# A change to a kernel

A Trainium2 kernel in raw Bass. Each change is traced through the code before it is run; then its result is given, and at the end why.

## The inputs

From the reference program:

~~~python
D_MODEL = 1024
BATCH = 1
SEQ = 256
DEPTH = 2
D_MIX = D_MODEL
GROUP_W = D_MIX // 4
ROPE_THETA = 500000.0
NORM_EPS = 1e-6
Q_BLOCK = 128
NEG = -1e30
FORCE = 1e4
F32 = jnp.float32
MLA_HEADS = 4
MLA_NOPE = 64
MLA_ROPE = 32
MLA_V = GROUP_W // MLA_HEADS
MLA_Q_RANK = 192
MLA_KV_RANK = 128
NSA_HEADS = 4
NSA_HD = GROUP_W // NSA_HEADS
NSA_ROT = NSA_HD // 4
CMP_STRIDE = 16
CMP_LEN = 2 * CMP_STRIDE
SEL_LEN = 64
SEL_TOPN = 16
WINDOW = 512
LRU_W = GROUP_W
LRU_BLOCKS = 4
LRU_BW = LRU_W // LRU_BLOCKS
LRU_C = 8.0
CONV_W = 4
SSD_HEADS = 4
SSD_HD = GROUP_W // SSD_HEADS
SSD_GROUPS = 2
SSD_STATE = 128
SSD_CHUNK = 128
SSD_DI = SSD_HEADS * SSD_HD
SSD_XBC = SSD_DI + 2 * SSD_GROUPS * SSD_STATE
MLA_COLS = MLA_Q_RANK + MLA_KV_RANK + MLA_ROPE
NSA_COLS = NSA_HEADS * NSA_HD + 6 * NSA_HD + 3 * NSA_HEADS
LRU_COLS = 2 * LRU_W
SSD_COLS = SSD_DI + SSD_XBC + SSD_HEADS
IN_COLS = MLA_COLS + NSA_COLS + LRU_COLS + SSD_COLS
D_FF = 3584
N_EXPERTS = 8
TOP_K = 2
~~~

The reference program's inputs, by name, type and shape:

~~~text
x: float32 [1, 256, 1024]
positions: int32 [256]
norm_mix: float32 [2, 1024]
w_in: float32 [2, 1024, 2544]
mla_q_norm: float32 [2, 192]
mla_w_uq: float32 [2, 192, 384]
mla_kv_norm: float32 [2, 128]
mla_w_ukv: float32 [2, 128, 512]
nsa_cmp_pe: float32 [2, 2, 32, 64]
nsa_w_cmp: float32 [2, 2, 2048, 64]
lru_conv_w: float32 [2, 4, 256]
lru_conv_b: float32 [2, 256]
lru_w_gate: float32 [2, 2, 4, 64, 64]
lru_b_gate: float32 [2, 2, 256]
lru_lambda: float32 [2, 256]
ssd_conv_w: float32 [2, 4, 768]
ssd_conv_b: float32 [2, 768]
ssd_dt_bias: float32 [2, 4]
ssd_a_log: float32 [2, 4]
ssd_d: float32 [2, 4]
group_norm: float32 [2, 4, 256]
w_out: float32 [2, 1024, 1024]
norm_ffn: float32 [2, 1024]
ffn_w_gate: float32 [1, 1024, 3584]
ffn_w_up: float32 [1, 1024, 3584]
ffn_w_down: float32 [1, 3584, 1024]
moe_router: float32 [1, 1024, 8]
moe_w_gate: float32 [1, 8, 1024, 3584]
moe_w_up: float32 [1, 8, 1024, 3584]
moe_w_down: float32 [1, 8, 3584, 1024]
norm_final: float32 [1024]
~~~

## The kernel

This version passes the check below. Parts that the changes do not touch are left out, as marked.

~~~python
from contextlib import ExitStack
import numpy as np
import concourse.bass as bass
from concourse import mybir
F32 = mybir.dt.float32
F32R = mybir.dt.float32r
I32 = mybir.dt.int32
U32 = mybir.dt.uint32
ALU = mybir.AluOpType
ACT = mybir.ActivationFunctionType
AX = mybir.AxisListType
P = 128
# ... lines 13 to 15 left out
MLA_H, NOPE, ROPE, QR, KVR = 4, 64, 32, 192, 128
QK = NOPE + ROPE
HD, NROT, NH = 64, 16, 4
CSTRIDE, CLEN = 16, 32
SSD_H, SSD_G = 4, 2
GW = 256
RING = 7
SLOT = 2048
FC = 512
SPLIT = 3
W_OUT_ORDER = (2, 3, 0, 1)
def trunk(nc, x, positions, norm_mix, w_in, mla_q_norm, mla_w_uq, mla_kv_norm, mla_w_ukv, nsa_cmp_pe,
# ... lines 28 to 30 left out
    D = x.shape[2]
    S = x.shape[1]
    L = norm_mix.shape[0]
    TB = S // P
# ... lines 35 to 39 left out
    NC = S // CSTRIDE - 1
    O_NSA = QR + KVR + ROPE
# ... lines 42 to 51 left out
    MIX_SLOTS, FFN_SLOTS = 14, 6 * NCH
    assert MIX_SLOTS % RING == 0 and FFN_SLOTS % RING == 0
    BASE_MIX = [0, MIX_SLOTS + FFN_SLOTS]
# ... lines 55 to 58 left out
    with ctx:
        def sb(name, shape, dt=F32):
# ... lines 61 to 64 left out
        ident = sb("ident", [P, P])
# ... lines 66 to 73 left out
        prow = sb("prow", [P, L, P])
        par = sb("par", [P, L, P])
        w_uq = sb("w_uq", [96, 2, 384])
        w_ukv = sb("w_ukv", [P, 512])
        w_cmp = sb("w_cmp", [P, CLEN, HD])
        pe_row = sb("pe_row", [CLEN, L, P])
        pe_t = sb("pe_t", [P, L, CLEN])
        lru_w = sb("lru_w", [P, L, 2, 2, P])
        ssd_par = sb("ssd_par", [P, L, 3, SSD_H])
        neg_a = sb("neg_a", [P, L, SSD_H])
        lru_c = sb("lru_c", [P, L, 4])
        lru_t = sb("lru_t", [P, L, 6, 2])
        half_b = sb("half_b", [P, L, 4])
        router = sb("router", [P, KT, NE])
        gfin = sb("gfin", [P, D])
# ... lines 89 to 94 left out
        trig = sb("trig", [P, 2, TB, 16])
        xres = sb("xres", [P, TB, D])
        hn = sb("hn", [P, TB, D])
# ... lines 98 to 101 left out
        WORK = 24832
        work_at = -(-nc.sbuf_base // 32) * 32
        work = sb("work", [P, WORK])
        used = [0]
        def take(*shape):
            n = int(np.prod(shape))
            at = used[0]
            used[0] += n
            assert used[0] <= WORK, used
            v = work[:, at:at + n]
            if len(shape) > 1:
                names = " ".join("abcd"[:len(shape)])
                v = v.rearrange(f"p ({names}) -> p {names}", **dict(zip("bcd", shape[1:])))
            return v
        lraw = take(4, 3 + S)
        yd = work[:, 0:TB * GW].rearrange("p (t c) -> p t c", t=TB)
        xraw = take(6, 3 + S)
        yn = work[:, used[0] - 6 * (3 + S):used[0] - 6 * (3 + S) + 3 * TB * GW]\
            .rearrange("p (i t c) -> p i t c", i=3, t=TB)
        ffn_scratch = used[0]
        def parts(name, *shape):
            used[0] += -used[0] % 8
            t = nc.alloc_sbuf_tensor_at(name, [P] + list(shape), F32R, offset=work_at + 4 * used[0])
            used[0] += int(np.prod(shape))
            assert used[0] <= WORK, used
# ... lines 127 to 132 stand in the diff
        split_end = used[0]
        hidT_hi = parts("hidT_hi", 2, FT * P)
        hidT_lo = parts("hidT_lo", 2, FT * P)
        in_scratch = used[0]
        hT_hi = parts("hT_hi", KT, S)
        hT_lo = parts("hT_lo", KT, S)
        yT_hi, yT_lo = hT_hi, hT_lo
        dense_end = used[0]
# ... lines 141 to 170 stand in the diff
        ckvn = take(TB, KVR)
        rt = take(4, TB * 4 * 16)
        gates = take(TB, 3 * NH)
        dts = take(6, TB, SSD_H)
        ot = take(GW)
        assert used[0] <= in_scratch
        used[0] = in_scratch
        prob = take(2, 4, S)
        probT = take(2, 8 * P)
# ... lines 180 to 187 stand in the diff
        lth = hn[:, 0, :].rearrange("p (i t) -> p i t", i=4)
        lt1, lt2 = (hn[:, 1, i * 2 * S:(i + 1) * 2 * S].rearrange("p (i t) -> p i t", i=2) for i in range(2))
        lrstd = lt2[:, 0, :]
        la, ld, lb, lgate = (hT[:, 2 * i:2 * i + 2, :] for i in range(4))
        yT = hT
        used[0] = in_scratch
# ... lines 194 to 196 left out
        ysb = take(D)
        assert used[0] <= dense_end
        used[0] = dense_end
# ... lines 200 to 220 left out
        banks = [ctx.enter_context(nc.psum_tensor(f"bank{i}", [P, 512], F32)) for i in range(8)]
        slot_full = [sem(f"slot_full{i}") for i in range(RING)]
        x_in, prow_in, mixw_in, misc_in = sem("x_in"), sem("prow_in"), sem("mixw_in"), sem("misc_in")
# ... lines 224 to 226 left out
        for_dve, dve_took = sem("for_dve"), sem("dve_took")
        for_act, act_took = sem("for_act"), sem("act_took")
# ... lines 229 to 233 left out
        cn_ready, cT_ready = sem("cn_ready"), sem("cT_ready")
        qk_roped, nsa_roped, cin_ready, gate_th = sem("qk_roped"), sem("nsa_roped"), sem("cin_ready"), sem("gate_th")
        cmp_ready, exp_ready, masked = sem("cmp_ready"), sem("exp_ready"), sem("masked")
        o_ready, yn_ready, yT_ready = sem("o_ready"), sem("yn_ready"), sem("yT_ready")
        lru_conv, ssd_conv = sem("lru_conv"), sem("ssd_conv")
        lru_vec, lru_act, ssd_vec, ssd_act = sem("lru_vec"), sem("lru_act"), sem("ssd_vec"), sem("ssd_act")
        dec_ready = sem("dec_ready")
        hi_ready, lo_ready, units_used = sem("hi_ready"), sem("lo_ready"), sem("units_used")
# ... lines 242 to 252 left out
        PR, n = {}, 0
# ... lines 254 to 269 left out
        KV0 = O_NSA + NH * HD
# ... lines 271 to 287 left out
        mark = {}
        block = ctx.enter_context(nc.Block())
        @block.tensor
        def _(pe):
            gave = [0, 0]
            def bank(who):
                k = gave[who]
                gave[who] += 1
                if k >= 4:
                    pe.wait_ge((dve_took, act_took)[who], k - 3)
                return banks[4 * who + k % 4]
            given = [0, 0]
            def give(mm, who):
                given[who] += 1
                s = (for_dve, for_act)[who]
                filled_by[who].append((s, given[who]))
                mm.then_inc(s, 1)
# ... lines 305 to 329 left out
            def parts_of(u0, base, at, low):
                if low:
                    pe.wait_ge(lo_ready, u0 + (at + 1))
                else:
                    pe.wait_ge(hi_ready, u0 + (at + 1))
                return (w_lo if low else w_hi)[:, (base + at) % SPLIT, :]
            def ffn(n, base, x_hi, x_lo, u0, s0, more=None):
# ... lines 337 to 366 left out
                def turn_hid(c):
                    for i in range(n):
                        v = (c * n + i) % 2
                        pe.wait_ge(hid_ready, s0 + (c * n + i + 1))
                        for f in range(FT):
                            mm = pe.transpose(banks[2 + v][:, f * P:(f + 1) * P], hid[:, v, f * P:(f + 1) * P],
                                              ident[:, :])
                        mm.then_inc(hidT_done, 1)
                for c in range(NCH):
# ... lines 376 to 387 left out
                    if more is not None:
# ... lines 389 to 394 left out
                if n > 1:
                    turn_hid(NCH - 1)
                down(NCH - 1, 0)
                down(NCH - 1, 1)
# ... lines 399 to 404 stand in the diff
                        if first:
                            pe.wait_ge(hT_lo_ready, 8 * l + 2 * h + 2)
                        for low in (False, True):
                            w = parts_of(p, p, h, low).rearrange("p (k n) -> p k n", k=4)
                            for tb in range(TB):
                                t = slice(tb * P, (tb + 1) * P)
                                for k in range(4):
                                    mm = products3(b[tb][:, 0:n], hT_hi[:, 4 * h + k, t], hT_lo[:, 4 * h + k, t],
                                                   w[:, k, 0:n], h == 0 and k == 0, h == 1 and k == 3, low)
                                if h == 1 and low and tb == 0:
# ... lines 415 to 423 stand in the diff
                                for k in range(4):
                                    start, stop = h == 0 and k == 0, h == 1 and k == 3
                                    if z and i >= 2:
                                        t = slice((i - 2) * P, (i - 1) * P)
                                        mm = products3(b[i][:, 0:GW], hT_hi[:, 4 * h + k, t], hT_lo[:, 4 * h + k, t],
                                                       w[:, k, GW:2 * GW], start, stop, low)
                                        continue
                                    wk = w[:, k, i * P:(i + 1) * P]
                                    mm = pe.matmul(b[i][:, 0:S], wk, hT_hi[:, 4 * h + k, :],
                                                   start=start and not low, stop=stop and low)
                                    if not low:
                                        pe.matmul(b[i][:, 0:S], wk, hT_lo[:, 4 * h + k, :], start=False, stop=False)
                                if h == 1 and low and i < 3:
# ... lines 437 to 473 stand in the diff
                    for i in range(2):
                        c0 = O_NSA + (2 * hp + i) * HD
                        for tb in range(TB):
                            mm = pe.transpose(b[0:HD, (2 * i + tb) * P:(2 * i + tb + 1) * P],
                                              utok[:, tb, c0:c0 + HD], ident[:, :])
                    give(mm, 1)
                b = bank(1)
                for tb in range(TB):
                    pe.transpose(b[:, tb * P:(tb + 1) * P], utok[:, tb, KV0:KV0 + 2 * HD], ident[:, :])
                for tb in range(TB):
                    mm = pe.transpose(b[0:HD, S + tb * P:S + (tb + 1) * P],
                                      utok[:, tb, KV0 + 2 * HD:KV0 + 3 * HD], ident[:, :])
                give(mm, 1)
                b = bank(1)
                for tb in range(TB):
                    mm = pe.transpose(b[0:HD, tb * P:(tb + 1) * P],
                                      utok[:, tb, KV0 + 4 * HD:KV0 + 5 * HD], ident[:, :])
                give(mm, 1)
                mark["nsa", l] = gave[1]
                pe.wait_ge(qk_roped, l + 1)
                for src in (qtok, kcat):
                    for hp in range(2):
                        b = bank(1)
                        for i in range(2):
                            for tb in range(TB):
                                mm = pe.transpose(b[0:QK, (2 * i + tb) * P:(2 * i + tb + 1) * P],
                                                  src[:, tb, 2 * hp + i, :], ident[:, :])
                        give(mm, 1)
                pe.wait_ge(act_took, gave[1])
                def scores(n):
                    br, tb = AJ[n]
                    t0, t1 = tb * P, (tb + 1) * P
                    nk = NC if br == "cmp" else t1
# ... lines 507 to 509 left out
                    for g in range(4 // per):
                        b = bank(0)
                        for i in range(per):
                            h = g * per + i
                            q, k = {"mla": (qT[0:QK, h, t0:t1], kT[0:QK, h, 0:nk]),
                                    "cmp": (nqT[0:HD, h, t0:t1], kcT[0:HD, :]),
                                    "sel": (nqT[0:HD, h, t0:t1], ksT[0:HD, 0:nk]),
                                    "win": (nqT[0:HD, h, t0:t1], kwT[0:HD, 0:nk])}[br]
                            mm = pe.matmul(b[:, i * nk:(i + 1) * nk], q, k, start=True, stop=True)
                        give(mm, 0)
                    mark["scores", l, n] = gave[0]
                def turn_probs(n):
# ... lines 522 to 526 left out
                    rows = NC if br == "cmp" else P
# ... lines 528 to 535 left out
                def products(n):
# ... lines 537 to 539 left out
                    pe.wait_ge(act_took, mark["probT", l, n])
# ... lines 541 to 567 left out
                def lru_gates():
                    pe.wait_ge(lru_conv, l + 1)
# ... lines 570 to 652 left out
                def project_output(i):
                    if i == 0:
                        pe.wait_ge(act_took, gave[1])
# ... lines 656 to 677 left out
                pe.wait_ge(act_took, gave[1])
                pe.wait_ge(dve_took, gave[0])
# ... lines 680 to 747 left out
        def _(sp):
# ... lines 749 to 767 left out
            def ffn_load(wg, wu, wd, at, p):
                (w, c), h = FFN_ORDER[at // 2], at % 2
                if w == "down":
                    r0 = c * FC + h * 256
                    dst, src = slot_r(p), wd[r0:r0 + 256, :]
                else:
                    dst = slot_k(p)
                    src = (wg if w == "gate" else wu)[h * 512:(h + 1) * 512, c * FC:(c + 1) * FC]
                sp.dma_start(dst, src.rearrange("(k p) n -> p k n", p=P)).then_inc(slot_full[p % RING], 16)
# ... lines 777 to 803 left out
            for at in range(FFN_SLOTS):
                wait_free(BASE_FFN[0] + at)
                ffn_load(ffn_w_gate[0], ffn_w_up[0], ffn_w_down[0], at, BASE_FFN[0] + at)
            mixer_loads(1)
            for at in range(RING):
                wait_free(BASE_FFN[1] + at)
# ... lines 810 to 825 left out
        def _(pool):
            chain = [0]
            def link(ins):
                chain[0] += 1
                ins.then_inc(pool_chain, 1)
                pool.wait_ge(pool_chain, chain[0])
            pool.dma_start(pos_i[:, :], positions.rearrange("(t p) -> p t", p=P),
                           allow_slow_non_contiguous=True).then_inc(pos_in, 16)
            def mixer_weights(l):
                pool.dma_start(w_uq[:, :, :], mla_w_uq[l].rearrange("(i p) n -> p i n", p=96)).then_inc(mixw_in, 16)
                pool.dma_start(w_ukv[:, :], mla_w_ukv[l]).then_inc(mixw_in, 16)
                for i in range(2):
                    pool.dma_start(w_cmp[i * HD:(i + 1) * HD, :, :],
                                   nsa_w_cmp[l, i].rearrange("(j d) e -> d j e", d=HD)).then_inc(mixw_in, 16)
            inv_freq = np.float32(ROPE_THETA) ** (-np.arange(0, ROPE, 2, dtype=np.float32) / np.float32(ROPE))
# ... lines 841 to 843 left out
            link(pool.memset(ident[:, :], 0.0))
# ... lines 845 to 848 left out
            link(pool.affine_select(out=ident[:, :], in_=ident[:, :], compare_op=ALU.not_equal, fill=1.0, base=0,
# ... lines 850 to 856 left out
            for tb in range(TB):
                for m, fill in ((cmask, 0.0), (cmbias, NEG)):
                    link(pool.affine_select(out=m[:, tb, :], in_=m[:, tb, :], compare_op=ALU.is_ge, fill=fill,
                                            base=tb * P - (CLEN - 1), pattern=[[-CSTRIDE, NC]],
# ... lines 861 to 865 left out
            def roots(n, i=0, last=True):
                c0 = 4 * sets[0] + i
# ... lines 868 to 870 left out
                link(pool.tensor_scalar(stat[:, c0:c0 + n], stat[:, c0:c0 + n], EPS, None, ALU.add))
                pool.tensor_tensor(rstd[:, c0:c0 + n], stat[:, c0:c0 + n], minus_half[:, 0:n], ALU.pow)\
                    .then_inc(rstd_ready, 1)
            for l in range(L):
                roots(1, 0, False)
                roots(1, 1)
                if l == 0:
# ... lines 878 to 883 left out
                        pool.dma_start(lru_w[o:o + 64, :, :, :, o:o + 64].rearrange("i l g k j -> i (l g k) j"),
                                       lru_w_gate.rearrange("l g (k q) i j -> q i (l g k) j", q=2)[odd])\
                            .then_inc(misc_in, 16)
                    pool.dma_start(router[:, :, :], moe_router[0].rearrange("(k p) e -> p k e", p=P))\
# ... lines 888 to 907 stand in the diff
                    pool.wait_ge(*filled_by[0][mark["cmp", 0] - 1])
                    mixer_weights(1)
                roots(1, 0, False)
                roots(1, 1)
# ... lines 912 to 914 left out
        def _(act):
            chain = [0]
            took = [0]
            def link(ins):
                chain[0] += 1
                ins.then_inc(act_chain, 1)
                act.wait_ge(act_chain, chain[0])
            def filled():
                b = banks[4 + took[0] % 4]
                act.wait_ge(*filled_by[1][took[0]])
                took[0] += 1
                return b
# ... lines 927 to 935 left out
            def split(p, dmas=1, n=512):
                fills[p % RING] += 16 * dmas
                act.wait_ge(slot_full[p % RING], fills[p % RING])
                if p >= SPLIT:
                    act.wait_ge(units_used, p - SPLIT + 1)
                dst = w_hi[:, p % SPLIT, :].rearrange("p (k n) -> p k n", k=4)
                act.activation(dst[:, :, 0:n], slot_k(p)[:, :, 0:n], ACT.Copy).then_inc(hi_ready, 1)
            def split_input(norm):
                for g in range(4):
                    act.wait_ge(dve_took, mark["turned", norm, g])
                    act.activation(hT_hi[:, 2 * g:2 * g + 2, :], hT[:, 2 * g:2 * g + 2, :], ACT.Copy)\
                        .then_inc(hT_hi_ready, 1)
            def ffn(n, base, u0, s0, fill0, filled0, ahead, more=None):
                landed = [0] * RING
                def split(at):
                    i = (base + at) % RING
                    landed[i] += 16
                    if at < ahead:
                        return
                    act.wait_ge(slot_full[i], fill0 + (filled0[i] + landed[i]))
                    act.wait_ge(units_used, u0 + (at - SPLIT + 1))
                    act.activation(w_hi[:, (base + at) % SPLIT, :], ring[:, i, :], ACT.Copy).then_inc(hi_ready, 1)
# ... lines 958 to 962 left out
                for c in range(NCH):
                    split(at_gate(c, 0))
                    split(at_gate(c, 1))
                    if c == 0 and more is not None:
# ... lines 967 to 976 left out
                        split(at_down(c - 1, 0))
                        split(at_down(c - 1, 1))
                split(at_down(NCH - 1, 0))
                split(at_down(NCH - 1, 1))
# ... lines 981 to 986 stand in the diff
                    if l > 0:
                        act.wait_ge(res_ready, 2 + tb + 1)
                    mean_square(5 * l, tb, xres[:, tb, :], D, hn[:, tb, :])
# ... lines 990 to 995 left out
                split(p + 2, 2, UB + SSD_H)
                if l == 0:
                    act.wait_ge(rope_args, 1)
                    act.activation(trig[:, :, :, :], rr[:, :, :, :], ACT.Sin).then_inc(trig_ready, 1)
# ... lines 1000 to 1003 left out
                for unit, n in ((0, UA), (1, UB + SSD_H)):
                    split(p + 3 + 2 * unit, 1 if unit else 2, 512 if unit else UB + SSD_H)
                    split(p + 4 + 2 * unit)
                    for tb in range(TB):
                        b = filled()
                        act.activation(utok[:, tb, unit * UA:unit * UA + n], b[:, 0:n], ACT.Copy)\
                            .then_inc(act_took, 1)
                act.wait_ge(act_took, took[0])
                for tb in range(TB):
                    mean_square(5 * l + 1, tb, utok[:, tb, 0:QR], QR, junk[:, 0, 0:QR])
                    mean_square(5 * l + 1, 2 + tb, utok[:, tb, QR:QR + KVR], KVR, junk[:, 1, 0:KVR])
                act.activation(gates[:, :, :], utok[:, :, O_LRU - 3 * NH:O_LRU], ACT.Tanh, scale=0.5)\
# ... lines 1016 to 1025 left out
                for i in range(4):
                    b = filled()
                    act.activation(xraw[:, i, 3:3 + S], b[:, 0:S], ACT.Copy).then_inc(act_took, 1)
                for tb in range(TB):
                    b = filled()
                    act.activation(qtok[:, tb, :, :], b[:, 0:MLA_H * QK].rearrange("p (h d) -> p h d", h=MLA_H),
                                   ACT.Copy).then_inc(act_took, 1)
                    v = filled()[:, :].rearrange("p (h d) -> p h d", h=MLA_H)
                    act.activation(kcat[:, tb, :, 0:NOPE], v[:, :, 0:NOPE], ACT.Copy)
                    act.activation(vtok[:, tb, :, :], v[:, :, NOPE:], ACT.Copy).then_inc(act_took, 1)
                for hp in range(2):
                    b = filled()
                    act.activation(nqT[0:HD, 2 * hp:2 * hp + 2, :],
                                   b[0:HD, :].rearrange("p (h t) -> p h t", h=2), ACT.Copy).then_inc(act_took, 1)
                b = filled()
                act.activation(kvcT[:, :], b[:, 0:S], ACT.Copy)
                act.activation(ksT[0:HD, :], b[0:HD, S:2 * S], ACT.Copy).then_inc(act_took, 1)
                b = filled()
                act.activation(kwT[0:HD, :], b[0:HD, 0:S], ACT.Copy).then_inc(act_took, 1)
                for dst in (qT, kT):
                    for hp in range(2):
                        b = filled()
                        act.activation(dst[0:QK, 2 * hp:2 * hp + 2, :],
                                       b[0:QK, :].rearrange("p (h t) -> p h t", h=2), ACT.Copy)\
                            .then_inc(act_took, 1)
                def exps(n):
                    br, tb = AJ[n]
                    nk = NC if br == "cmp" else (tb + 1) * P
                    act.wait_ge(dve_took, mark["scores", l, n])
# ... lines 1055 to 1058 left out
                def turned_probs(n):
                    br, tb = AJ[n]
                    if n >= 2:
                        act.wait_ge(*filled_by[0][mark["pv", l, n - 2] - 1])
                    rows = NC if br == "cmp" else P
                    for i in range(1 if br == "cmp" else tb + 1):
                        b = filled()
                        act.activation(probT[0:rows, n % 2, i * 512:(i + 1) * 512], b[0:rows, :], ACT.Copy)\
                            .then_inc(act_took, 1)
                for n in range(len(AJ) + 1):
# ... lines 1069 to 1072 left out
                    if n == 0:
                        if l == 0:
                            act.wait_ge(half_b_ready, 1)
                        for g in range(2):
# ... lines 1077 to 1080 left out
                            e.then_inc(act_took, 1)
# ... lines 1082 to 1087 left out
                    if n == 2:
                        act.wait_ge(ssd_conv, l + 1)
                        act.activation(xbc[:, :, :], xbc[:, :, :], ACT.Silu)
                        act.activation(zs[:, :, :], zs[:, :, :], ACT.Silu).then_inc(ssd_act, 1)
                    if n == 4:
                        act.wait_ge(ssd_vec, 4 * l + 3)
                        act.activation(dec0[:, :, :], dec0[:, :, :], ACT.Exp)
                        act.activation(dec1[:, :, :], dec1[:, :, :], ACT.Exp).then_inc(ssd_act, 1)
# ... lines 1096 to 1098 left out
                    if n == 6:
                        act.wait_ge(lru_vec, 5 * l + 4)
                        act.activation(lt1[:, :, :], lgate[:, :, :], ACT.Square, scale=GW ** -0.5).then_inc(lru_act, 1)
# ... lines 1102 to 1112 left out
                for i, q in enumerate(W_OUT_ORDER):
# ... lines 1114 to 1117 left out
                    else:
                        act.wait_ge(dve_took, mark["yT", l, 2 if q == 3 else q])
# ... lines 1120 to 1164 left out
        def _(dve):
            chain = [0]
            took = [0]
            def link(ins):
                chain[0] += 1
                ins.then_inc(dve_chain, 1)
                dve.wait_ge(dve_chain, chain[0])
            counts = {}
            def signal(ins, name, s):
                counts[name] = counts.get(name, 0) + 1
                ins.then_inc(s, 1)
                dve.wait_ge(s, counts[name])
            def filled():
                b = banks[took[0] % 4]
                dve.wait_ge(*filled_by[0][took[0]])
                took[0] += 1
                return b
            def take_bank(ins):
                ins.then_inc(dve_took, 1)
                dve.wait_ge(dve_took, took[0])
            dve.memset(prow[:, :, :], 0.0).then_inc(prow_zero, 1)
            dve.memset(lru_w[:, :, :, :, :], 0.0).then_inc(lru_w_zero, 1)
            dve.wait_ge(inv_ready, ROPE // 2)
# ... lines 1188 to 1217 left out
            def normed(l2, turn_set):
# ... lines 1219 to 1224 left out
                c0 = PR["ffn" if which else "mix"]
                for g in range(6):
# ... lines 1227 to 1231 left out
                    if g >= 2 and l2 < 3:
                        dve.wait_ge(hT_hi_ready, 4 * l2 + g - 1)
                        at = slice(2 * (g - 2), 2 * (g - 1))
                        dve.tensor_tensor(hT_lo[:, at, :], hT[:, at, :], hT_hi[:, at, :].bitcast(F32), ALU.subtract)\
                            .then_inc(hT_lo_ready, 1)
            def rope(v, cos, sin, shape):
                n = int(np.prod(shape[1:]))
                names = " ".join("abc"[:len(shape) - 1])
                r = [rt[:, i, 0:n].rearrange(f"p ({names}) -> p {names}", **dict(zip("bc", shape[2:])))
                     if len(shape) > 2 else rt[:, i, 0:n] for i in range(4)]
                for i, (a, t) in enumerate(((v[0], cos), (v[1], sin), (v[1], cos), (v[0], sin))):
                    link(dve.tensor_tensor(r[i], a, t, ALU.mult))
                link(dve.tensor_tensor(v[0], r[0], r[1], ALU.subtract))
                return dve.tensor_tensor(v[1], r[2], r[3], ALU.add)
            def split(p, n=512):
                dve.wait_ge(hi_ready, p + 1)
                hi = w_hi[:, p % SPLIT, :].bitcast(F32).rearrange("p (k n) -> p k n", k=4)
                dst = w_lo[:, p % SPLIT, :].rearrange("p (k n) -> p k n", k=4)
                dve.tensor_tensor(dst[:, :, 0:n], slot_k(p)[:, :, 0:n], hi[:, :, 0:n], ALU.subtract)\
                    .then_inc(lo_ready, 1)
            def add_sums(tb):
                for half in range(2):
                    r = xres[:, tb, half * 512:(half + 1) * 512]
                    ins = dve.tensor_tensor(r, r, banks[4 + 2 * tb + half][:, :], ALU.add)
                    if half == 1:
                        signal(ins, "res", res_ready)
                    else:
                        link(ins)
            def ffn(n, base, u0, s0, ahead, more=None):
                def split(at):
                    if at < ahead:
                        return
                    dve.wait_ge(hi_ready, u0 + (at + 1))
                    v = (base + at) % SPLIT
                    dve.tensor_tensor(w_lo[:, v, :], ring[:, (base + at) % RING, :], w_hi[:, v, :].bitcast(F32),
                                      ALU.subtract).then_inc(lo_ready, 1)
# ... lines 1268 to 1280 left out
                for c in range(NCH):
                    split(at_gate(c, 0))
                    split(at_gate(c, 1))
                    if c == 1:
                        hidden(0)
                        if more is not None:
# ... lines 1287 to 1291 left out
                    if c >= 1:
# ... lines 1293 to 1295 left out
                        if more is not None:
                            more(c)
                split(at_down(NCH - 1, 0))
                split(at_down(NCH - 1, 1))
# ... lines 1300 to 1305 stand in the diff
                    split(p)
                normed(2 * l, 5 * l)
                if l == 0:
                    split(p)
                split(p + 1)
                split(p + 2, UB + SSD_H)
# ... lines 1312 to 1325 left out
                split(p + 3, UB + SSD_H)
# ... lines 1327 to 1330 left out
                dve.wait_ge(act_took, mark["u", l])
                bias = ssd_par[:, l, 0:1, :].broadcast_to([P, TB, SSD_H])
                link(dve.tensor_tensor(dts[:, 0, :, :], utok[:, :, O_LRU:O_LRU + SSD_H], bias, ALU.add))
                link(dve.tensor_scalar(dts[:, 1, :, :], dts[:, 0, :, :], -1.0, None, ALU.mult))
                signal(dve.tensor_tensor(dts[:, 1, :, :], dts[:, 1, :, :], dts[:, 0, :, :], ALU.max),
# ... lines 1336 to 1339 left out
                for tb in range(TB):
                    link(dve.tensor_scalar(cqn[:, tb, :], utok[:, tb, 0:QR], rstd[:, r0 + tb:r0 + tb + 1], None,
                                           ALU.mult))
                    ins = dve.tensor_scalar(ckvn[:, tb, :], utok[:, tb, QR:QR + KVR],
# ... lines 1344 to 1346 left out
                    else:
                        signal(ins, "cn", cn_ready)
                split(p + 8)
                for i in range(4):
# ... lines 1351 to 1374 stand in the diff
                                            ALU.mult))
# ... lines 1376 to 1393 stand in the diff
                link(rope((v[:, :, :, 0:16], v[:, :, :, 16:32]), trig[:, 1, :, :].unsqueeze(2).broadcast_to(sh),
# ... lines 1395 to 1400 stand in the diff
                    pos = pe_t[:, l, 16 * i:16 * i + 16].unsqueeze(2).broadcast_to([P, 16, NC])
                    ins = dve.tensor_tensor(cin[:, 16 * i:16 * i + 16, :], src, pos, ALU.add)
                    if i == 0:
                        link(ins)
                    else:
                        signal(ins, "cin", cin_ready)
                dve.wait_ge(gate_th, l + 1)
                link(dve.tensor_scalar(gates[:, :, :], gates[:, :, :], 0.5, 0.5, ALU.mult, ALU.add))
                def score_rows(n):
                    br, tb = AJ[n]
                    nk = NC if br == "cmp" else (tb + 1) * P
                    if n >= 2:
                        dve.wait_ge(act_took, mark["probT", l, n - 2])
                    per = 4 if br == "cmp" else 512 // nk
                    scale = float(QK if br == "mla" else HD) ** -0.5
                    m = cmbias[:, tb, :] if br == "cmp" else cbias[:, P - tb * P:2 * P]
                    for g in range(4 // per):
                        b = filled()
# ... lines 1419 to 1422 left out
                        take_bank(ins)
                def mask_cmp(n):
                    tb = AJ[n][1]
                    dve.wait_ge(exp_ready, 8 * l + n + 1)
                    signal(dve.tensor_tensor(prob[:, n % 2, :, 0:NC], prob[:, n % 2, :, 0:NC],
                                             cmask[:, tb:tb + 1, :].broadcast_to([P, 4, NC]), ALU.mult),
                           "masked", masked)
                def outputs(n):
# ... lines 1431 to 1433 left out
                    if br != "mla":
                        i = ("cmp", "sel", "win").index(br)
                        link(dve.tensor_tensor(coef[:, n, :], coef[:, n, :],
                                               gates[:, tb, i:i + 3 * NH - 2:3], ALU.mult))
                    b = filled()
                    c = coef[:, n, :].unsqueeze(2).broadcast_to([P, 4, HD])
                    dst = {"mla": oa[:, tb, :], "sel": ob[:, tb, :]}.get(br, ot[:, :])
                    take_bank(dve.tensor_tensor(dst.rearrange("p (h d) -> p h d", h=4),
                                                b[:, 0:GW].rearrange("p (h d) -> p h d", h=4), c, ALU.mult))
                    if br in ("win", "cmp"):
                        ins = dve.tensor_tensor(ob[:, tb, :], ob[:, tb, :], ot[:, :], ALU.add)
                        if n == len(AJ) - 1:
                            signal(ins, "o", o_ready)
                        else:
                            link(ins)
                g = lraw[:, 2:4, 3:3 + S]
# ... lines 1450 to 1455 stand in the diff
                        outputs(n - 2)
                    if n == 0:
                        dve.wait_ge(ssd_act, 3 * l + 1)
                        dve.wait_ge(lam_logs, 3)
                        link(dve.scalar_tensor_tensor(out=dts[:, 4, :, :], in0=dts[:, 0, :, :], scalar=0.0,
                                                      in1=dts[:, 3, :, :], op0=ALU.max, op1=ALU.add))
                        signal(dve.scalar_tensor_tensor(out=dts[:, 5, :, :], in0=dts[:, 4, :, :], scalar=-1.0,
                                                        in1=neg_a[:, l:l + 1, :].broadcast_to([P, TB, SSD_H]),
# ... lines 1464 to 1466 left out
                        signal(dve.tensor_tensor(lgate[:, :, :], lgate[:, :, :], g, ALU.mult), "lru_vec", lru_vec)
                    if n == 1:
                        dve.wait_ge(act_took, mark["lgate", l])
                        for i in range(2):
# ... lines 1471 to 1473 left out
                            else:
                                signal(ins, "lru_vec", lru_vec)
                    if n == 2:
# ... lines 1477 to 1481 left out
                        signal(dve.scalar_tensor_tensor(out=lb[:, :, :], in0=lb[:, :, :], scalar=0.0,
# ... lines 1483 to 1486 left out
                        link(dve.scalar_tensor_tensor(out=lt1[:, :, :], in0=lth[:, 2:4, :], scalar=1.0, in1=xb[:, :, :],
# ... lines 1488 to 1491 left out
                    if n == 3:
                        b = filled()
                        take_bank(dve.tensor_copy(xtok[:, :, :], b[:, :].rearrange("p (t c) -> p t c", t=TB)))
                        for tb in range(TB):
                            link(dve.tensor_tensor(xdt[:, tb, :].rearrange("p (h d) -> p h d", h=SSD_H),
                                                   xtok[:, tb, :].rearrange("p (h d) -> p h d", h=SSD_H),
                                                   dts[:, 4, tb, :].unsqueeze(2).broadcast_to([P, SSD_H, HD]), ALU.mult))
                        b = filled()
                        take_bank(dve.tensor_scalar(nacs[:, :, :], b[:, 0:TB * SSD_H].rearrange("p (t h) -> p t h", t=TB),
                                                    -1.0, None, ALU.mult))
                        for hp in range(2):
                            b = filled()
                            for i in range(2):
                                h = 2 * hp + i
                                link(dve.tensor_scalar(dec0[:, h, :], b[:, i * S:(i + 1) * S], nacs[:, 0, h:h + 1], 0.0,
                                                       ALU.add, ALU.min))
                                ins = dve.tensor_scalar(dec1[:, h, :], b[:, i * S + P:(i + 1) * S], nacs[:, 1, h:h + 1],
# ... lines 1509 to 1521 left out
                    if n == 5:
# ... lines 1523 to 1526 left out
                        for d, w in ((dec0, S), (dec1, P)):
                            b = filled()
                            for g_ in range(SSD_G):
                                v = d[:, 2 * g_:2 * g_ + 2, :]
                                sc = b[:, g_ * w:(g_ + 1) * w].unsqueeze(1).broadcast_to([P, 2, w])
                                ins = dve.tensor_tensor(v, v, sc, ALU.mult)
# ... lines 1533 to 1557 left out
                    if n == 9:
                        dve.wait_ge(lru_act, 5 * l + 5)
                        link(dve.reciprocal(lrstd[:, :], lrstd[:, :]))
                        for i in range(2):
                            ins = dve.scalar_tensor_tensor(out=yT[:, 4 + i, :], in0=lgate[:, i, :],
# ... lines 1563 to 1662 left out
            def gathered(jobs_before):
                dve.wait_ge(xg_done, jobs_before + 1)
                for i in range(2):
                    gain = par[:, 1, PR["ffn"] + 4 * i:PR["ffn"] + 4 * i + 4].unsqueeze(2).broadcast_to([P, 4, P])
                    ins = dve.tensor_tensor(xg[:, 4 * i:4 * i + 4, :],
# ... lines 1668 to 1673 left out
            def add_combined(tb, b0, blocks_before):
                dve.wait_ge(comb_done, blocks_before + 1)
                for half in range(2):
                    r = xres[:, tb, half * 512:(half + 1) * 512]
                    ins = dve.tensor_tensor(r, r, banks[b0 + half][:, :], ALU.add)
# ... lines 1679 to 1723 left out
            for tb in range(TB):
                dve.wait_ge(rstd_ready, 7 * L + tb + 1)
# ... lines 1726 to 1731 left out
def kernel(**inputs):
# ... lines 1733 to 1736 left out
    for name in _INS:
        a = np.ascontiguousarray(inputs[name])
        arrays[f"in_{name}_dram"] = a
        args.append(nc.dram_tensor(f"in_{name}_dram", a.shape, mybir.dt.from_np(a.dtype), kind="ExternalInput").ap())
# ... lines 1741 to 1744 left out
~~~

## The check

Each version is built for the chip and then run in the instruction-level simulator with its race detector on. The run must end, and the outputs must be finite and agree with the reference within bounds. A version can fail by a data race, a semaphore race, a deadlock, NaN or inf, wrong values, a read of memory that it has not written, or a refusal by the build. The simulator fills memory that was never written with NaN and refuses most reads of bytes that still belong to an earlier tile.

## Change 1, to the kernel above

~~~diff
--- before.py
+++ after.py
@@ -127,6 +127,7 @@
             return t
         sgate = take(2, FC)
         hid = take(2, FC)
+        used[0] += -used[0] % 8
         split_at = used[0]
         w_hi = parts("w_hi", SPLIT, SLOT)
         w_lo = parts("w_lo", SPLIT, SLOT)
@@ -141,30 +142,21 @@
         used[0] = ffn_scratch
         utok = take(TB, UT)
         assert used[0] <= split_at
-        used[0] = split_at
-        cqT = take(2, S)
-        ckvT = take(S)
-        qtok = take(TB, MLA_H, QK)
-        kcat = take(TB, MLA_H, QK)
-        vtok = take(TB, MLA_H, HD)
-        qT = take(MLA_H, S)
-        kT = take(MLA_H, S)
-        nqT = take(NH, S)
-        kvcT = take(S)
-        ksT = take(S)
-        kwT = take(S)
-        cin = take(CLEN, NC)
-        kcT = take(NC)
-        vc = take(HD)
-        xb = take(2, S)
-        xbc = take(6, S)
-        xtok = take(TB, GW)
-        xdt = take(TB, GW)
-        nacs = take(TB, SSD_H)
-        conv_at = used[0]
-        dec0 = take(SSD_H, S)
-        dec1 = take(SSD_H, P)
-        assert used[0] <= split_end
+        def at(start, *shape):
+            used[0] = start
+            return take(*shape)
+        mix_bufs = []
+        for l in range(L):
+            i0 = (BASE_MIX[l] + 7) % SPLIT
+            b1, b2 = (split_at + SLOT * i for i in (i0, SPLIT + i0))
+            b3, b4, b5, b6 = (split_at + SLOT * (SPLIT * j + (i0 + i) % SPLIT) for j in range(2) for i in (1, 2))
+            mix_bufs.append((
+                at(b1, TB, MLA_H, QK), take(TB, MLA_H, QK), take(TB, MLA_H, HD),
+                at(b2, 2, S), take(6, S),
+                at(b3, MLA_H, S), take(MLA_H, S),
+                at(b4, NH, S), take(S), take(S), take(S), take(NC), take(HD), take(TB, SSD_H),
+                at(b5, CLEN, NC), take(TB, GW), take(TB, GW), take(SSD_H, P),
+                at(b6, SSD_H, S)))
         used[0] = split_end
         junk = take(2, 256)
         cqn = take(TB, QR)
@@ -180,8 +172,11 @@
         assert used[0] <= dense_end
         used[0] = dense_end
         zs = take(TB, GW)
+        out_at = used[0]
         oa = take(TB, GW)
         ob = take(TB, GW)
+        cqT = work[:, out_at:out_at + 2 * S].rearrange("p (i t) -> p i t", i=2)
+        ckvT = work[:, out_at + 2 * S:out_at + 3 * S]
         rmin = take(8, 4)
         rsum = take(8, 4)
         coef = take(8, 4)
@@ -399,6 +394,8 @@
             for l in range(L):
                 turn_normed(2 * l)
                 p = BASE_MIX[l]
+                (qtok, kcat, vtok, xb, xbc, qT, kT, nqT, kvcT, ksT, kwT, kcT, vc, nacs, cin, xtok, xdt, dec1,
+                 dec0) = mix_bufs[l]
                 def by_token(p, n, first):
                     b = [bank(1), bank(1)]
                     for h in range(2):
@@ -415,9 +412,11 @@
                                     give(mm, 1)
                         mm.then_inc(units_used, 1)
                     filled_by[1].append((units_used, p + 2))
-                def by_channel(p, who, z=False):
+                def by_channel(p, who, z=False, between=None):
                     b = [bank(who) for _ in range(4)]
                     for h in range(2):
+                        if h == 1 and between is not None:
+                            between()
                         for low in (False, True):
                             w = parts_of(p, p, h, low).rearrange("p (k n) -> p k n", k=4)
                             for i in range(4):
@@ -437,37 +436,38 @@
                                     give(mm, who)
                         mm.then_inc(units_used, 1)
                     filled_by[who].append((units_used, p + 2))
+                def turn_latents():
+                    pe.wait_ge(cn_ready, l + 1)
+                    b = bank(0)
+                    for i in range(2):
+                        for tb in range(TB):
+                            mm = pe.transpose(b[0:96, (2 * i + tb) * P:(2 * i + tb + 1) * P],
+                                              cqn[:, tb, i * 96:(i + 1) * 96], ident[:, :])
+                    give(mm, 0)
+                    b = bank(0)
+                    for tb in range(TB):
+                        mm = pe.transpose(b[:, tb * P:(tb + 1) * P], ckvn[:, tb, :], ident[:, :])
+                    give(mm, 0)
+                def up_project():
+                    pe.wait_ge(cT_ready, l + 1)
+                    pe.wait_ge(mixw_in, 64 * (l + 1))
+                    for tb in range(TB):
+                        b = bank(1)
+                        for i in range(2):
+                            mm = pe.matmul(b[:, 0:384], cqT[0:96, i, tb * P:(tb + 1) * P], w_uq[:, i, :],
+                                           start=(i == 0), stop=(i == 1))
+                        give(mm, 1)
+                        b = bank(1)
+                        give(pe.matmul(b[:, :], ckvT[:, tb * P:(tb + 1) * P], w_ukv[:, :], start=True, stop=True), 1)
+                    mark["qkv", l] = gave[1]
                 by_token(p, UA, True)
                 by_token(p + 2, UB + SSD_H, False)
                 mark["u", l] = gave[1]
                 by_channel(p + 4, 0)
-                by_channel(p + 6, 1)
+                by_channel(p + 6, 1, between=turn_latents)
                 mark["D", l] = gave[1]
-                by_channel(p + 8, 0, z=True)
-                mark["E", l] = gave[0]
+                by_channel(p + 8, 0, z=True, between=up_project)
                 p += 10
-                pe.wait_ge(cn_ready, l + 1)
-                b = bank(0)
-                for i in range(2):
-                    for tb in range(TB):
-                        mm = pe.transpose(b[0:96, (2 * i + tb) * P:(2 * i + tb + 1) * P],
-                                          cqn[:, tb, i * 96:(i + 1) * 96], ident[:, :])
-                give(mm, 0)
-                b = bank(0)
-                for tb in range(TB):
-                    mm = pe.transpose(b[:, tb * P:(tb + 1) * P], ckvn[:, tb, :], ident[:, :])
-                give(mm, 0)
-                pe.wait_ge(cT_ready, l + 1)
-                pe.wait_ge(mixw_in, 64 * (l + 1))
-                for tb in range(TB):
-                    b = bank(1)
-                    for i in range(2):
-                        mm = pe.matmul(b[:, 0:384], cqT[0:96, i, tb * P:(tb + 1) * P], w_uq[:, i, :],
-                                       start=(i == 0), stop=(i == 1))
-                    give(mm, 1)
-                    b = bank(1)
-                    give(pe.matmul(b[:, :], ckvT[:, tb * P:(tb + 1) * P], w_ukv[:, :], start=True, stop=True), 1)
-                mark["qkv", l] = gave[1]
                 pe.wait_ge(nsa_roped, l + 1)
                 for hp in range(2):
                     b = bank(1)
@@ -888,20 +888,6 @@
                         .then_inc(misc_in, 16)
                     pool.dma_start(gfin[:, :], norm_final[:].partition_broadcast(P)).then_inc(misc_in, 16)
                 roots(4)
-                pool.wait_ge(act_took, mark["D", l])
-                pool.wait_ge(dve_took, mark["E", l])
-                taps = work[:, conv_at:conv_at + 6 * S].rearrange("p (i t) -> p i t", i=6)
-                def over_time(name, i):
-                    return par[:, l, PR[name] + i:PR[name] + i + 6].unsqueeze(2).broadcast_to([P, 6, S])
-                link(pool.tensor_tensor(xbc[:, :, :], xraw[:, :, 0:S], over_time("scw", 0), ALU.mult))
-                link(pool.tensor_tensor(xbc[:, :, :], xbc[:, :, :], over_time("scb", 0), ALU.add))
-                for t in range(1, 4):
-                    link(pool.tensor_tensor(taps, xraw[:, :, t:t + S], over_time("scw", 6 * t), ALU.mult))
-                    ins = pool.tensor_tensor(xbc[:, :, :], xbc[:, :, :], taps, ALU.add)
-                    if t < 3:
-                        link(ins)
-                    else:
-                        ins.then_inc(ssd_conv, 1)
                 roots(2)
                 roots(4)
                 if l == 0:
@@ -981,6 +967,8 @@
                 turned(NCH - 1)
             for l in range(L):
                 p = BASE_MIX[l]
+                (qtok, kcat, vtok, xb, xbc, qT, kT, nqT, kvcT, ksT, kwT, kcT, vc, nacs, cin, xtok, xdt, dec1,
+                 dec0) = mix_bufs[l]
                 if l > 0:
                     split(p)
                 for tb in range(TB):
@@ -1300,6 +1288,8 @@
                 turned(NCH - 1)
             for l in range(L):
                 p = BASE_MIX[l]
+                (qtok, kcat, vtok, xb, xbc, qT, kT, nqT, kvcT, ksT, kwT, kcT, vc, nacs, cin, xtok, xdt, dec1,
+                 dec0) = mix_bufs[l]
                 link(dve.memset(lraw[:, 0:2, 0:3], 0.0))
                 link(dve.memset(xraw[:, :, 0:3], 0.0))
                 if l > 0:
@@ -1351,24 +1341,12 @@
                     b = filled()
                     take_bank(dve.tensor_copy(lraw[:, i, 3:3 + S], b[:, 0:S]))
                 cosn, sinn = trig[:, 1, :, 0:16:2], trig[:, 0, :, 0:16:2]
-                for c0, n, step in ((O_NSA, NH, HD), (KV0, 3, 2 * HD)):
+                def rope_nsa(c0, n, step):
                     v = utok[:, :, c0:c0 + n * step].rearrange("p t (h d) -> p t h d", h=n)
                     sh = [P, TB, n, NROT // 2]
-                    ins = rope((v[:, :, :, 0:8], v[:, :, :, 8:16]), cosn.unsqueeze(2).broadcast_to(sh),
-                               sinn.unsqueeze(2).broadcast_to(sh), sh)
-                    if c0 == O_NSA:
-                        link(ins)
-                    else:
-                        signal(ins, "nsa_roped", nsa_roped)
-                v = utok[:, :, QR + KVR:QR + KVR + ROPE]
-                link(rope((v[:, :, 0:16], v[:, :, 16:32]), trig[:, 1, :, :], trig[:, 0, :, :], [P, TB, 16]))
-                split(p + 9)
-                for i in range(2):
-                    b = filled()
-                    take_bank(dve.tensor_copy(xraw[:, 4 + i, 3:3 + S], b[:, 0:S]))
-                for tb in range(TB):
-                    b = filled()
-                    take_bank(dve.tensor_copy(zs[:, tb, :], b[:, 0:GW]))
+                    return rope((v[:, :, :, 0:8], v[:, :, :, 8:16]), cosn.unsqueeze(2).broadcast_to(sh),
+                                sinn.unsqueeze(2).broadcast_to(sh), sh)
+                link(rope_nsa(O_NSA, NH, HD))
                 b = filled()
                 gain = par[0:96, l, PR["qn"]:PR["qn"] + 2].unsqueeze(2).broadcast_to([96, 2, S])
                 take_bank(dve.tensor_tensor(cqT[0:96, :, :], b[0:96, :].rearrange("p (k t) -> p k t", k=2), gain,
@@ -1376,18 +1354,24 @@
                 b = filled()
                 take_bank(dve.tensor_scalar(ckvT[:, :], b[:, 0:S], pcol(l, "kvn"), None, ALU.mult))
                 signal(dve.tensor_copy(flag[:, 0:1], ones[:, 0:1]), "cT", cT_ready)
-                def conv(dst, raw, w, bias_, n):
-                    for i in range(n):
+                signal(rope_nsa(KV0, 3, 2 * HD), "nsa_roped", nsa_roped)
+                split(p + 9)
+                v = utok[:, :, QR + KVR:QR + KVR + ROPE]
+                link(rope((v[:, :, 0:16], v[:, :, 16:32]), trig[:, 1, :, :], trig[:, 0, :, :], [P, TB, 16]))
+                def conv(dst, raw, w, bias_, n, lo, hi):
+                    for i in range(lo, hi):
                         link(dve.tensor_scalar(dst[:, i, :], raw[:, i, 0:S], pcol(l, w, i), pcol(l, bias_, i),
                                                ALU.mult, ALU.add))
                         for t in range(1, 4):
                             ins = dve.scalar_tensor_tensor(out=dst[:, i, :], in0=raw[:, i, t:t + S],
                                                            scalar=pcol(l, w, n * t + i), in1=dst[:, i, :],
                                                            op0=ALU.mult, op1=ALU.add)
-                            if not (t == 3 and i == n - 1):
+                            if not (t == 3 and i == hi - 1):
                                 link(ins)
                     return ins
-                signal(conv(xb, lraw, "lcw", "lcb", 2), "lru_conv", lru_conv)
+                dve.wait_ge(act_took, mark["D", l])
+                signal(conv(xb, lraw, "lcw", "lcb", 2, 0, 2), "lru_conv", lru_conv)
+                link(conv(xbc, xraw, "scw", "scb", 6, 0, 3))
                 dve.wait_ge(act_took, mark["qkv", l])
                 sh = [P, TB, MLA_H, ROPE // 2]
                 v = qtok[:, :, :, NOPE:QK]
@@ -1395,6 +1379,12 @@
                           trig[:, 0, :, :].unsqueeze(2).broadcast_to(sh), sh))
                 kpe = utok[:, :, QR + KVR:QR + KVR + ROPE].unsqueeze(2).broadcast_to([P, TB, MLA_H, ROPE])
                 signal(dve.tensor_copy(kcat[:, :, :, NOPE:QK], kpe), "qk_roped", qk_roped)
+                for i in range(2):
+                    b = filled()
+                    take_bank(dve.tensor_copy(xraw[:, 4 + i, 3:3 + S], b[:, 0:S]))
+                for tb in range(TB):
+                    b = filled()
+                    take_bank(dve.tensor_copy(zs[:, tb, :], b[:, 0:GW]))
                 dve.wait_ge(act_took, mark["nsa", l])
                 for i in range(2):
                     src = kvcT[:, 16 * i:16 * i + 16 * NC].rearrange("p (n j) -> p j n", j=16)
@@ -1450,6 +1440,10 @@
                 for n in range(len(AJ) + 2):
                     if n < len(AJ):
                         score_rows(n)
+                    if n == 0:
+                        link(conv(xbc, xraw, "scw", "scb", 6, 3, 4))
+                    if n == 1:
+                        signal(conv(xbc, xraw, "scw", "scb", 6, 4, 6), "ssd_conv", ssd_conv)
                     if 1 <= n <= len(AJ) and AJ[n - 1][0] == "cmp":
                         mask_cmp(n - 1)
                     if n >= 2:
~~~

### Trace

1. Hunks in order.
 - Layout: `used[0]` is rounded to 8 before `split_at`. The mixer buffers become per-layer tuples `mix_bufs` over six 2048-word slots of `w_hi`/`w_lo`.
 - `cqT`, `ckvT` become views over `oa`/`ob`.
 - PE: unpacks the tuple. `by_channel` gains `between`, and the latent transposes and up-projections move inside units p+6/7 and p+8/9. `mark["E"]` goes.
 - Pool: the SSD convolution and its two waits go.
 - ACT, DVE: unpack the tuple.
 - DVE: `rope_nsa` is split, the latent takes precede the z takes, and `conv` gets `lo, hi` and also does `xbc`. The `xraw[4:6]`/`zs` takes move after `qk_roped`. The last convolutions move to n=0 and n=1, with `ssd_conv` signalled from DVE.

2. Sizes. S=256, TB=2, NC=15.
 - b1: `qtok` 768 + `kcat` 768 + `vtok` 512 = 2048, exactly one slot.
 - b2: `xb` 512 + `xbc` 1536 = 2048.
 - b3: 1024+1024 = 2048.
 - b4: 1024+256·3+15+64+8 = 1879.
 - b5: 480+512+512+512 = 2016.
 - b6: 1024.

 None spills. `lraw` 1036 + `xraw` 1554 + 2048 = 4638, padded to 4640. `parts` already rounded to 4640, so `w_hi` does not move, and `w_lo` starts 3·2048 later, as b2, b5 and b6 assume. The tuple's order matches the 19 unpacked names. The new function `at` is shadowed by locals in `take` and the ffn loops, harmlessly.

3. Which units own those slots? NCH=7, FFN_SLOTS=42, BASE_MIX=[0,56]. Layer 0: i0=7%3=1. Layer 1: 63%3=0. So b1/b2 are the hi/lo slots of unit p+7, b3/b5 of p+8 and b4/b6 of p+9. These are the last input units in their slots.

4. Can `xb`/`xbc` be written while unit p+7 is still read from `w_lo`? DVE does `dve.wait_ge(act_took, mark["D", l])`. The fourth ACT take of p+6/7 waits `filled_by[1]` entry `(units_used, p + 2)` with argument p+6, so units_used ≥ p+8: layer 0, 8, meaning units 0..7 are done. Closed. `qtok`, `kcat`, `vtok` are first written by ACT after takes fed by `up_project`, which PE issues after unit p+7; the Trainium skill's TensorE page states that matmuls complete in program order. DVE's own read of `w_hi` for p+7 precedes the `lo_ready` that PE awaited.

5. b3 to b6. `qT`/`kT` and `nqT`, `kvcT`, `ksT` and `kwT` are written from PE transposes issued after all of `by_channel(p + 8, ...)`. `cin` waits `act_took` at `mark["nsa", l]`, later again. `xtok`, `xdt`, `dec0`, `dec1` and `nacs` are written at n=3 or so. All follow units p+8 and p+9.

6. `cqT` (512 words) covers `oa`, and `ckvT` covers half of `ob`. PE reads both in `up_project`. `outputs` first writes `oa`/`ob` at n=2, after `filled()` on a PE product issued much later. DVE also waited `act_took` at `mark["qkv", l]`. In layer 1 the overwrite follows layer 0's whole output and FFN. Only rows 0:96 of `cqT` are read, and those are written.

7. PSUM and bank order, layer 0.
 - who=0: `lraw` k=0..3, latents k=4,5, z unit k=6..9.
 - who=1: tokens k=0..3, p+6 k=4..7, up-projection k=8..11.

 Open groups in p+6 hold banks 4..7 while the transposes write two of the low four. Open groups in p+8 hold the low four while `up_project` writes the high four. No zero region is shared. DVE takes four `lraw`, `cqT`, `ckvT`, two `xraw`, two `zs`: the same order. ACT takes four `xraw`, then q, kv, q, kv: the same.

8. Deadlock? PE, after unit p+6, waits `cn_ready`. DVE signals it after its earlier splits, from ACT's mean squares and Pool's `roots(4)`; Pool no longer waits for `D` there. Banks k=4,5 need dve_took 1,2, which come after DVE `split(p + 8)`. That needs `hi_ready` p+9, and ACT's split of p+8 needs units_used p+6, met at the end of unit p+5.
 Opening p+8 needs dve_took up to 6 (k=9), supplied by the latent takes, which DVE does before any z take. `up_project` waits `cT_ready`, signalled before `split(p + 9)`. Banks k=8..11 need act_took 5..8, the `xraw` takes, which need unit p+7. That unit's low part precedes p+8's on DVE. ACT's split of p+9 needs units_used p+7, met before PE waits `cn_ready`. DVE reaches `D` only after `split(p + 9)`, so the second half of p+8/9 can run. No cycle in the printed lines.

9. `conv`. Pool used columns `6 * t` onward; DVE uses `pcol(l, w, n * t + i)` with n=6, the same columns, and the first instruction multiplies by tap 0 and adds the bias. Ranges 0..3, 3..4 and 4..6 cover six channels. The unlinked last instruction of each is linked or signalled by the caller. Channels 0..3 of `xraw` are complete at `D`. Channels 4,5 are DVE takes with a wait, before n=1. Columns 0:3 are memset at the layer start. Operands are SBUF fp32 with [P,1] scalars on all partitions: legal.

10. `ssd_conv` now rises once per layer on DVE, and ACT waits `l + 1` at n==2. At n=1 DVE needs `score_rows(1)`, then signals. At n=0 it needs `ssd_act` 3l+1, one count before the Silu increment. ACT exps 0 and 1 precede its n==2 wait. `zs` is written earlier on DVE with waits, so the Silu is covered too.

11. `rope_nsa` reuses `rt`. Each return is linked or signalled before the next rope. PE waits `nsa_roped` before reading `utok`, and the kpe rope ends before `kcat` is filled.

12. Can the w_out splits (units p+10..p+13) overwrite live buffers? b1/b2 are reused by p+10, b3/b5 by p+11, b4/b6 by p+12. Units_used alone does not protect: p+12 would wait only for p+10. The old layout had `vtok` and `qT` under layer 0's p+10 hi slot, and `nqT` under layer 1's p+12 hi slot, so ACT's order had to be late there already. `vc` and `kcT` used to lie at offset about 7151, in a lo slot written by DVE. They now lie in p+12's hi slot, written by ACT. ACT's `turned_probs` waits for products two jobs back, but the w_out split position and the order of `AJ` are in lines left out. A fault would need `cmp` as the last job and a split ahead of its product; the printed lines do not show it.

13. Removed Pool waits ordered only its own convolution; nothing printed reads `mark["E"]` or `conv_at` afterwards.

14. Weighing. Capacity, slot ownership, bank order and the wait graph all close. The riskiest new access is DVE's write of `xb`/`xbc` over unit p+7's low part, closed by `dve.wait_ge(act_took, mark["D", l])`. What remains is the unseen w_out order against `vc`, which would be a race. The forecast is a pass.

Verdict before the run: it passes the check (chance of passing: 77 in 100).

### Result

The version passed the check. It also gave the right result on a Trainium2 chip.

## Why change 1 passed

A near version failed with a data race:

~~~text
RaceCondition: Single-core race (core 0)
WRITE(work) without proper synchronization with prior op READ(w_hi_49) which is DVE instruction #82, but this WRITE is only synchronized with DVE instructions through #75.
Prior Instruction I-7277 : DVE TensorTensor wait:S[hi_ready]>=10 out=[dt.float32r@w_lo_50_set:[[6144, 128], [1, 2048]]] in=[dt.float32@ring_set+4096:[[14336, 128], [1, 2048]], dt.float32@w_hi_49_set:[[6144, 128], [1, 2048]]] op=AluOpType.subtract  update:S[lo_ready]++1
[cut]
~~~

From that version to this one:

~~~diff
--- before.py
+++ after.py
@@ -128,4 +128,5 @@
         sgate = take(2, FC)
         hid = take(2, FC)
+        used[0] += -used[0] % 8
         split_at = used[0]
         w_hi = parts("w_hi", SPLIT, SLOT)
~~~

Passing hinges on each mixer buffer lying inside a slot whose last input unit is finished before the write. `lraw`, `xraw`, `sgate` and `hid` end at word 4638, and `parts` rounds `w_hi` up to 4640. The added `used[0] += -used[0] % 8` makes `split_at` 4640 as well.

Without it `b1` of layer 0 is 4638 + 2048 = 6686, and the first two words of `qtok` fall in slot 0, which spans 4640 to 6687 and also holds unit p+9 (9 % 3 = 0). The near run's read fits: `hi_ready` >= 10 and `ring_set+4096` (slot 9 % 7 = 2) are `split(p + 9)`.

The message cuts the writer; it is likely ACT's copy into `qtok`. That copy follows `up_project`, which waits `cT_ready`. Between the `cT_ready` signal and `split(p + 9)` lie the six instructions of `rope_nsa(KV0, 3, 2 * HD)`, so #75 and #82 match exactly.

With the rounding, `qtok` touches only p+7's slot. PE issues `up_project` after that unit, having awaited its `lo_ready`. In the earlier kernel the up-projection followed all of `by_channel(p + 8, 0, z=True)`, whose products wait for p+9's `lo_ready`. There all of `qtok` (words 5406 to 6173) lay in slot 0, and the later write made that harmless. The rule comes from the code and the message.

The trace in hindsight. The forecast was right. Steps 2 to 4 decided it: 4638 padded to 4640, slot ownership by unit, and the order of `qtok` after p+7. Step 2 gave both numbers but did not say that a `split_at` of 4638 would put `qtok` into p+9's slot; step 14 named `xb`/`xbc` as riskiest instead. No conclusion proved false, but the `who=0` counts of steps 7 and 8 start too low: they leave out the banks filled before, among them those of `turn_normed(2 * l)`, for which `split_input` waits on `dve_took`. That shifts the counts and not the order.

Step 12 rested on left-out lines for the w_out splits against `vc` and `kcT`; the pass settles that doubt in the simulator, and the chip gave the right result. Steps 8 and 10 also leaned on left-out lines, for the order of ACT's splits, takes and exps.

To carry over. When buffers are laid by hand over aligned slots so that some may be written while other slots are still read, compute each buffer's start against the slot's rounded start; two words of offset reach a neighbour that finishes later.
